# A change to a kernel

A Trainium2 kernel in raw Bass. Each change is traced through the code before it is run; then its result is given, and at the end why.

## The inputs

From the reference program:

~~~python
D_MODEL = 1024
BATCH = 1
SEQ = 512
DEPTH = 1
HEAD_DIM = 64
N_MIXERS = 4
GROUP_WIDTH = D_MODEL // N_MIXERS
N_GROUP_HEADS = GROUP_WIDTH // HEAD_DIM
BLOCK = 128
RMS_EPS = 1e-6
SWA_WINDOW = 128
SWA_KV_HEADS = N_GROUP_HEADS // 2
POOL_WINDOWS = (2, 4, 8, 16)
POOL_GROUP_CH = GROUP_WIDTH // len(POOL_WINDOWS)
CMP_LEN = 32
CMP_STRIDE = 16
SEL_BLOCK = 64
NSA_TOP_N = 16
NSA_WINDOW = 512
NSA_FORCE = 1e4
DN_CONV = 4
DN_CHUNK = 64
N_EXPERT_GROUPS = 4
EXPERTS_PER_GROUP = 4
EXPERT_TOP_K = 2
D_EXPERT = D_MODEL // 2
IN_SIZES = (GROUP_WIDTH, SWA_KV_HEADS * HEAD_DIM, SWA_KV_HEADS * HEAD_DIM,
            GROUP_WIDTH,
            GROUP_WIDTH, 6 * HEAD_DIM, 3 * N_GROUP_HEADS,
            3 * GROUP_WIDTH, GROUP_WIDTH, N_GROUP_HEADS, N_GROUP_HEADS)
IN_WIDTH = sum(IN_SIZES)
IN_OFFSETS = tuple(int(o) for o in np.cumsum(IN_SIZES)[:-1])
kernel_name = 'hybrid_parallel_heads_hier_moe'
F32 = jnp.float32
~~~

The reference program's inputs, by name, type and shape:

~~~text
x: float32 [1, 512, 1024]
c: float32 [1, 1024]
norm_mix: float32 [1, 1024]
norm_ffn: float32 [1, 1024]
final_norm: float32 [1024]
w_ada: float32 [1, 1024, 6144]
b_ada: float32 [1, 6144]
w_in: float32 [1, 1024, 2452]
w_out: float32 [1, 1024, 1024]
attn_sink: float32 [1, 4]
w_pool: float32 [1, 4, 64, 64]
pool_scale: float32 [1, 256]
cmp_pos: float32 [1, 2, 32, 64]
cmp_w1: float32 [1, 2, 2048, 64]
cmp_w2: float32 [1, 2, 64, 64]
conv_w: float32 [1, 4, 768]
a_log: float32 [1, 4]
dt_bias: float32 [1, 4]
dn_norm: float32 [1, 64]
w_route_group: float32 [1, 1024, 4]
b_route_group: float32 [1, 4]
w_route_expert: float32 [1, 1024, 16]
b_route_expert: float32 [1, 16]
w_gate: float32 [1, 4, 4, 1024, 512]
w_up: float32 [1, 4, 4, 1024, 512]
w_down: float32 [1, 4, 4, 512, 1024]
~~~

## The kernel

This version passes the check below. Parts that the changes do not touch are left out, as marked.

~~~python
import itertools
from contextlib import ExitStack
import concourse.bass as bass
from concourse import mybir
F32 = mybir.dt.float32
BF16 = mybir.dt.bfloat16
I32 = mybir.dt.int32
U32 = mybir.dt.uint32
ALU = mybir.AluOpType
ACT = mybir.ActivationFunctionType
AX = mybir.AxisListType
P = 128
D = 1024
KT = D // P
S = 512
ST = S // P
HD = 64
H = 4
GW = 256
IN_SIZES = dict(aq=256, ak=128, av=128, pool=256, cq=256, ckv=384, cg=12, dqkv=768, dz=256, db=4, da=4)
PRS = 6
# ... lines 22 to 31 left out
CMP_LEN, CMP_STRIDE = 32, 16
NCMP = (S - CMP_LEN) // CMP_STRIDE + 1
CH = 64
# ... lines 35 to 42 left out
NEG = -1e30
# ... lines 44 to 51 left out
def sbuf_map(nc):
    base = 16512
    tensors = {}
    def at(name, off, shape, dt=F32):
        n = 4 if dt in (F32, I32, U32) else 2
        for x in shape[1:]:
            n *= x
        assert base + off + n <= 229368, (name, off, n)
        tensors[name] = nc.alloc_sbuf_tensor_at(name, shape, dt, offset=base + off)
        return off + (n + 31) // 32 * 32
    K = 1024
# ... lines 63 to 65 left out
    o = at("w1", R0, [P, CMP_LEN, HD])
# ... lines 67 to 72 stand in the diff
    assert o <= R1 + 78 * K
    at("acc0", R1 + 78 * K, [P, 512])
    o = R1
# ... lines 76 to 78 left out
        o = at(n, o, [P, H, P])
# ... lines 80 to 92 stand in the diff
    at("x2", R1 + 64 * K + 256, [P, ST, D])
    at("y1", R1, [P, ST, D])
    at("y2", R1 + 16 * K, [P, ST, D])
# ... lines 96 to 147 left out
    o = at("cg", o, [P, ST, 12])
    o = at("zba", o, [P, ST, ZBA])
    o = at("idf", o, [P, P])
# ... lines 151 to 157 stand in the diff
    o = at("lev", o, [P, 6, P])
    o = at("small", o, [P, P])
    o = at("cols", o, [P, P])
# ... lines 161 to 179 left out
    o = at("tile_i", o, [P, E + EXTRA], I32)
# ... lines 181 to 187 stand in the diff
    ctx = ExitStack()
    T = sbuf_map(nc)
    n_st = [0]
    def stat(name, *shape, parts=P):
        w = 1
        for x in shape:
# ... lines 194 to 200 stand in the diff
            v = v.rearrange("p (a b c) -> p a b c", a=shape[0], b=shape[1])
        return v
    cT, csil = stat("cT", KT), stat("csil", KT)
    mod = stat("mod", 48)
# ... lines 205 to 207 left out
    sinkb, alogb, dtb = stat("sinkb", H), stat("alogb", H), stat("dtb", H)
    nsink = stat("nsink", H)
# ... lines 210 to 214 left out
    gate = stat("gate", ST, 12)
    sso, rso = stat("sso", ST, H), stat("rso", ST, H)
    poolrec = stat("poolrec", 16)
    nm = stat("nm", 4)
# ... lines 219 to 224 stand in the diff
    dve_link, pool_link = [None], [None]
    def sem(name):
        if name not in sems:
            sems[name] = ctx.enter_context(nc.semaphore(name))
        return sems[name]
# ... lines 230 to 236 left out
    idf, idb, cols = T["idf"], T["idb"], T["cols"]
# ... lines 238 to 247 left out
    FIRST = len(items)
# ... lines 249 to 253 left out
    NI = len(items)
    def item_bank(n):
        return PS[n % 6] if n < FIRST else PS[5 + 2 * (n % 2)]
    LEVELS = 5
    POINTS = ["tr", "dec", "kk", "ut"]
    for lv in range(1, LEVELS + 1):
# ... lines 260 to 266 left out
        at = POINTS.index(point)
        return LEAD + i * sum(FILL.values()) + sum(FILL.get(p, 0) for p in POINTS[:at])
    def items_within(a, b):
        return [FIRST + m for m, e in enumerate(ENDS) if a < e <= b]
    def items_at(i, point):
# ... lines 272 to 278 stand in the diff
        return i * sum(ADA_STEPS.values()) + sum(ADA_STEPS.get(p, 0) for p in POINTS[:at])
    def later(i, point, by):
        n = i * len(POINTS) + POINTS.index(point) - by
# ... lines 282 to 295 left out
    def bank_empty(eng, n):
        who, k = out_count[n]
        eng.wait_ge(sem("proj_out_" + who), k)
    def all_out(eng, n):
        for who in ("act", "dve"):
            k = max([c for w, c in out_count[:n + 1] if w == who])
            eng.wait_ge(sem("proj_out_" + who), k)
    def empty_item(eng, scalar, n):
        name, j, _ = items[n]
        bank = item_bank(n)
        signal = sem("proj_out_act" if scalar else "proj_out_dve")
        scale = 0.125 if name in ("cqT", "aqT") else 1.0
# ... lines 308 to 342 left out
    GROUP_OF = {"zba": 0, "kcvT": 3, "ksw": 3, "cqT": 4, "aqT": 5, "akT": 5, "plT": 5, "v": 5}
    def ada_slot(n):
        if n == 2:
# ... lines 346 to 378 stand in the diff
            pe.wait_ge(sem("w1_in"), 64)
            pe.wait_ge(sem("kpos"), 1)
        for l in ls:
            for b in range(2):
                pb = slice(HD * b, HD * b + HD)
                ins = t.matmul(SPARE[pb, 0:NCMP], T["w1"][pb, l, :],
# ... lines 385 to 566 stand in the diff
    def pool_compress(pool):
# ... lines 568 to 573 stand in the diff
            ins = g.tensor_tensor(T["kpos"][:, b, :].rearrange("p (n l) -> p n l", l=CMP_STRIDE), x,
                                  pos.unsqueeze(1).broadcast_to([P, S // CMP_STRIDE, CMP_STRIDE]), ALU.add)
        ins.then_inc(sem("kpos"), 1)
    def pool_windows(pool, n):
        g = nc.gpsimd
        link = pool_link[0]
        x, d = T["plT"], T["pd"]
# ... lines 581 to 588 stand in the diff
            g.tensor_copy(dst[p0:p1, c, 0:s], src[p0:p1, c, 0:s])
            link(g.tensor_tensor(dst[p0:p1, c, s:S], src[p0:p1, c, s:S], src[p0:p1, c, 0:S - s], ALU.add))
        p0, p1, c = HD * (n % 2), HD * (n % 2) + HD, n // 2
        pool.wait_ge(sem("cnt"), 1)
# ... lines 593 to 607 left out
    def sync_moe(sp):
        def load_x(i):
            sp.dma_start(T["xr"][:, i % 2], A["x"][0, i * P:(i + 1) * P, :]).then_inc(sem(f"xr_in{i % 2}"), 16)
        sp.wait_ge(sem("d_tok_pool"), ST)
# ... lines 612 to 620 stand in the diff
                sp.wait_ge(sem("oproj_mm"), ST)
# ... lines 622 to 627 left out
        sp.dma_start(T["fnb"][:], A["final_norm"].partition_broadcast(P)).then_inc(sem("fn_in"), 16)
# ... lines 629 to 675 left out
    def act_rows(act, n):
        act.wait_ge(sem("xg_tr"), n + 1)
        for k in range(4):
            ins = nc.scalar.activation(T["xgT"][:, k, :], PS[6][:, k * P:(k + 1) * P], ACT.Identity,
                                       scale=A2[:, k:k + 1], bias=mod[:, 24 + k:25 + k])
# ... lines 681 to 684 left out
    def act_hidden(act, n, b):
        act.wait_ge(sem("hid_tr"), n + 1)
        nc.scalar.activation(T["hidT"][:].rearrange("p a b -> p (a b)"), PS[2 * b][:, :],
                             ACT.Copy).then_inc(sem("hidT"), 1)
# ... lines 689 to 714 left out
    def output_products(i, ks):
        for k in ks:
            for n in range(2):
                ins = nc.tensor.matmul(PS[2 * (i % 2) + n][:, :], T["yT"][:, k, i * P:(i + 1) * P],
                                       T["wout"][:, k, n * 512:(n + 1) * 512], start=(k == Y_ORDER[0]),
# ... lines 720 to 731 stand in the diff
        t = nc.tensor
# ... lines 733 to 741 stand in the diff
                    pe.wait_ge(sem("x2"), i - 1)
                if i:
                    ins = output_products(i, Y_ORDER)
# ... lines 745 to 750 stand in the diff
                if w:
# ... lines 752 to 853 left out
    def dve_moe(dve):
        v = nc.vector
        link = dve_link[0]
# ... lines 857 to 910 left out
        rank, cnt, xe, t16, incl, bb = (T[n][:] for n in ("rank", "count", "xe", "t16", "incl", "bb"))
# ... lines 912 to 947 left out
        w1, w2, ed = T["w1t"][:], T["w2t"][:], T["ed"][:]
# ... lines 949 to 998 left out
        at = bass.IndirectOffsetOnAxis
# ... lines 1000 to 1022 left out
    def _(sp):
# ... lines 1024 to 1028 left out
        sp.dma_start(cT, A["c"][0].rearrange("(p k) -> p k", k=KT)).then_inc(sem("c_in"), 16)
# ... lines 1030 to 1045 left out
        for name, o in (("g1b", 2 * D), ("g2b", 5 * D)):
            sp.dma_start(T[name][:], A["b_ada"][0, o:o + D].partition_broadcast(P)).then_inc(sem("gb_in"), 16)
# ... lines 1048 to 1051 left out
        sp.dma_start(T["w1"][0:HD], w1v[0]).then_inc(sem("w1_in"), 16)
        sp.dma_start(T["w1"][HD:P], w1v[1]).then_inc(sem("w1_in"), 16)
# ... lines 1054 to 1060 stand in the diff
        link = pool_link[0] = Link(pool, sem("pool_step"))
        g = nc.gpsimd
        def select(t, pattern, base, cm, fill, op=ALU.is_ge):
            link(g.affine_select(out=t, in_=t, pattern=pattern, compare_op=op, fill=fill, base=base,
                                 channel_multiplier=cm))
# ... lines 1066 to 1071 left out
                     (T["tri"], 1.0), (T["sl"], 1.0), (T["lev"], 1.0)):
            link(g.memset(t[:], v))
# ... lines 1074 to 1080 stand in the diff
        select(T["tri"][:], [[1, P]], 0, -1, 0.0)
        select(T["tri"][:].rearrange("p (b r) -> p b r", b=2), [[-CH, 2], [0, CH]], 0, 1, 0.0)
        select(T["sl"][:], [[-1, P]], -1, 1, 0.0)
        select(T["sl"][:].rearrange("p (b r) -> p b r", b=2), [[CH, 2], [0, CH]], CH - 1, -1, 0.0)
        for lv in range(6):
            s = 1 << lv
            nb = P // (2 * s)
# ... lines 1088 to 1098 left out
        g.iota(T["tile_i"][:], pattern=[[P, E + EXTRA]], base=0, channel_multiplier=0).then_inc(sem("masks"), 1)
# ... lines 1100 to 1102 left out
        pool.wait_ge(sem("masks"), 1)
        for n in ("tok", "row", "tile"):
            link(g.tensor_copy(T[n if n == "tok" else n + "_n"][:], T[n + "_i"][:]))
        g.memset(T["state"][:], 0.0).then_inc(sem("masks"), 1)
# ... lines 1107 to 1120 left out
        pool.wait_ge(sem("proj_mm"), FIRST)
# ... lines 1122 to 1156 left out
    def _(act):
        link = Link(act, sem("act_step"))
# ... lines 1159 to 1170 left out
        for i in range(ST):
# ... lines 1172 to 1174 left out
            a.activation(T["hT"][:, 0:2, :].rearrange("p a b -> p (a b)"), T["x"][:, i, :], ACT.Square,
                         accum_out=ss[:, i:i + 1]).then_inc(sem("ss"), 1)
# ... lines 1177 to 1187 left out
            act.dma_start(T["wr"][:, :, c], A[name][0].rearrange("(k p) e -> p k e", p=P)).then_inc(sem("wr_in"), 16)
# ... lines 1189 to 1195 left out
                act.wait_ge(sem("proj_mm"), n + 1)
# ... lines 1197 to 1223 left out
        for i in range(ST):
# ... lines 1225 to 1228 left out
            a.activation(T["qdT"][:].rearrange("p a b -> p (a b)"), PS[0][0:HD, :], ACT.Copy).then_inc(sem("qT_out"), 1)
            empty_items(items_at(i, "tr"))
            act.wait_ge(sem("dec_mm"), i + 1)
            a.activation(T["dec"][:].rearrange("p a b -> p (a b)"), PS[2][:, :], ACT.Exp).then_inc(sem("dec"), 1)
            if i == 0:
                silu_conv(5)
                a.activation(T["zba"][:, :, 0:GW], T["zba"][:, :, 0:GW], ACT.Silu).then_inc(sem("scalars"), 1)
            empty_items(items_at(i, "dec") + items_at(i, "kk"))
            act.wait_ge(sem("uu_tr"), i + 1)
            a.activation(T["uu"][:].rearrange("p a b -> p (a b)"), PS[4][:, :], ACT.Copy).then_inc(sem("uu0"), 1)
            act.wait_ge(sem("inT_tr"), i + 1)
            a.activation(T["inT"][:].rearrange("p a b -> p (a b)"), PS[0][:, :], ACT.Copy).then_inc(sem("inT_out"), 1)
            empty_items(items_at(i, "ut"))
            for lv in range(1, LEVELS + 1):
                act.wait_ge(sem("y_mm"), 5 * i + lv)
                a.activation(T["yy"][:].rearrange("p a b -> p (a b)"), PS[1][:, :], ACT.Copy).then_inc(sem("yy"), 1)
                empty_items(items_at(i, f"y{lv}") + items_at(i, f"d{lv}"))
            act.wait_ge(sem("w_mm"), i + 1)
            a.activation(T["wT"][:].rearrange("p a b -> p (a b)"), PS[0][0:HD, :], ACT.Copy).then_inc(sem("wT_out"), 1)
# ... lines 1248 to 1250 left out
            a.activation(T["osb"][:, i, :], PS[1][:, 0:GW], ACT.Copy).then_inc(sem("o_out"), 1)
# ... lines 1252 to 1264 stand in the diff
    def _(dve):
        v = nc.vector
        link = dve_link[0] = Link(dve, sem("dve_step"))
# ... lines 1268 to 1289 left out
        for n in range(4):
            if n == 2:
                dve.wait_ge(sem("small_tr"), 1)
                v.tensor_copy(cols[:, 0:123], PS[7][:, 0:123]).then_inc(sem("cols"), 1)
# ... lines 1294 to 1296 left out
        dve.wait_ge(sem("cols"), 1)
        link(v.tensor_tensor(mod[:, 0:16], PS[6][:, 0:16], cols[:, 0:16], ALU.add))
        v.scalar_tensor_tensor(A1, mod[:, 8:16], 1.0, cols[:, 48:56], ALU.add, ALU.mult).then_inc(sem("A1"), 1)
# ... lines 1300 to 1307 left out
        dve.wait_ge(sem("masks"), 2)
        v.reciprocal(poolrec, poolrec).then_inc(sem("cnt"), 1)
# ... lines 1310 to 1372 left out
        def ada_out(hp):
# ... lines 1374 to 1379 left out
            else:
                c = slice(4 * hp, 4 * hp + 4)
                v.tensor_tensor(mod[:, c], PS[6][:, c], cols[:, c], ALU.add).then_inc(sem("ada_out"), 1)
        for n in range(FIRST):
            if items[n][2] == "dve":
                dve.wait_ge(sem("proj_mm"), n + 1)
# ... lines 1386 to 1404 left out
        def point(i, name):
# ... lines 1406 to 1412 stand in the diff
                out_of_ada.append(hp)
# ... lines 1414 to 1423 left out
        for i in range(ST):
# ... lines 1425 to 1441 left out
            v.tensor_tensor(tt[:], tt[:], idf[:].unsqueeze(1).broadcast_to([P, H, P]), ALU.add).then_inc(sem("tt"), 1)
# ... lines 1443 to 1445 left out
            for lv in range(1, LEVELS + 1):
# ... lines 1447 to 1449 left out
                if lv < 5:
                    dve.wait_ge(sem("dt_mm"), 4 * i + lv)
# ... lines 1452 to 1458 left out
            v.tensor_copy(T["u"][:], PS[1][:, 0:GW]).then_inc(sem("u_out"), 1)
# ... lines 1460 to 1462 left out
            for hf in range(2):
                c = 2 * i + hf
                pb = slice(CH * hf, CH * hf + CH)
                if c == 0:
                    v.tensor_copy(T["vnew"][pb], T["u"][pb]).then_inc(sem("vnew"), 1)
                    point(i, f"v{hf}")
                else:
                    point(i, f"v{hf}")
                    dve.wait_ge(sem("vn_mm"), c)
                    v.tensor_tensor(T["vnew"][pb], T["u"][pb], PS[1][pb, GW:2 * GW], ALU.subtract).then_inc(sem("vnew"), 1)
                if c < NCH - 1:
                    st = T["state"][:].rearrange("p (h d) -> p h d", h=H)
                    dve.wait_ge(sem("scan_mm"), c + 1)
                    link(v.tensor_tensor(st, st, cdec[0:HD, c, :].unsqueeze(2).broadcast_to([HD, H, HD]), ALU.mult))
                    v.tensor_tensor(T["state"][:], T["state"][:], PS[2][0:HD, 0:GW], ALU.add).then_inc(sem("state"), 1)
# ... lines 1478 to 1482 left out
        link(v.scalar_tensor_tensor(A2, mod[:, 32:40], 1.0, cols[:, 56:64], ALU.add, ALU.mult))
# ... lines 1484 to 1504 stand in the diff
        t = nc.tensor
# ... lines 1506 to 1514 left out
        t.transpose(PS[7][:, 0:123], T["small"][0:123, :], idf[0:123, 0:123]).then_inc(sem("small_tr"), 1)
# ... lines 1516 to 1538 left out
            pe.wait_ge(sem("masks"), 2)
# ... lines 1540 to 1549 left out
        for n in range(FIRST):
# ... lines 1551 to 1560 left out
            bank = item_bank(n)
# ... lines 1562 to 1569 left out
                    ins.then_inc(sem("proj_mm"), 1)
# ... lines 1571 to 1574 left out
        def projection_units():
            for n in range(FIRST, NI):
# ... lines 1577 to 1585 left out
                bank = item_bank(n)
                if name == "v":
                    tok = slice(j * P, (j + 1) * P)
# ... lines 1589 to 1592 left out
                                ins.then_inc(sem("proj_mm"), 1)
# ... lines 1594 to 1601 left out
                            ins.then_inc(sem("proj_mm"), 1)
# ... lines 1603 to 1622 left out
        for i in range(ST):
# ... lines 1624 to 1694 left out
            for hf in range(2):
                c = 2 * i + hf
                pb = slice(CH * hf, CH * hf + CH)
# ... lines 1698 to 1722 left out
        pe.wait_ge(sem("u_out"), ST)
# ... lines 1724 to 1739 stand in the diff
          "pool_scale", "cmp_pos", "cmp_w1", "cmp_w2", "conv_w", "a_log", "dt_bias", "dn_norm", "w_route_group",
# ... lines 1741 to 1755 left out
~~~

## The check

Each version is built for the chip and then run in the instruction-level simulator with its race detector on. The run must end, and the outputs must be finite and agree with the reference within bounds. A version can fail by a data race, a semaphore race, a deadlock, NaN or inf, wrong values, a read of memory that it has not written, or a refusal by the build. The simulator fills memory that was never written with NaN and refuses most reads of bytes that still belong to an earlier tile.

## Change 1, to the kernel above

~~~diff
--- before.py
+++ after.py
@@ -67,6 +67,10 @@
     o = at("kpos", o, [P, 2, S])
     o = at("w2", o, [P, HD])
     o = at("hid", o, [P, 32])
+    o = at("hide", o, [P, 32])
+    for n in ("pa", "pb", "pd"):
+        o = at(n, o, [P, 2, S])
+    assert o <= 32 * K
     R1 = 32 * K
     RW = at("wind", R1, [P, KT, WD])
     o = at("winr", RW, [P, KT, WR])
@@ -80,13 +84,14 @@
     for n in ("qn", "qd", "kn"):
         o = at(n, o, [P, 2, GW])
     assert o <= RW
-    o = at("pTr", R1, [P, 2, ST, S])
+    o = at("pTr", R1, [P, 2, 2, ST, P])
     o = at("pr", o, [P, PRS, S])
+    o = at("ce", o, [P, 2, ST, 2, 32])
+    o = at("cn", o, [P, ST, 2, 2, 32])
+    o = at("pTc", o, [P, S])
     assert o <= R1 + 32 * K
     at("gu1", R1, [P, 2, KT, F])
     o = at("wout", RW, [P, KT, D])
-    for n in ("pa", "pb", "pd"):
-        o = at(n, o, [P, 2, S])
     assert o <= R1 + 78 * K
     o = at("dn0", RW, [P, FT, D])
     at("dn1", o, [P, FT, D])
@@ -151,7 +156,7 @@
     o = at("idb", o, [P, P], BF16)
     o = at("negdiag", o, [P, P], BF16)
     o = at("negprev", o, [P, P], BF16)
-    o = at("negcmp", o, [P, ST, 2, NCMP], BF16)
+    o = at("negcmp", o, [P, ST, 2, 32], BF16)
     o = at("negdec", o, [P, H, P], BF16)
     o = at("tri", o, [P, P])
     o = at("sl", o, [P, P])
@@ -181,7 +186,7 @@
     o = at("acc1", o, [P, 512])
     o = at("vnew", o, [P, GW])
     o = at("wpool", o, [P, 2, HD])
-    o = at("st", o, [P, 472])
+    o = at("st", o, [P, 520])
     assert o <= 229368 - base, o - 229368 + base
     return tensors
 def build(nc, A, out):
@@ -194,7 +199,7 @@
             w *= x
         v = T["st"][0:parts, n_st[0]:n_st[0] + w]
         n_st[0] += w
-        assert n_st[0] <= 472, name
+        assert n_st[0] <= 520, name
         if len(shape) == 2:
             v = v.rearrange("p (a b) -> p a b", a=shape[0])
         if len(shape) == 3:
@@ -219,6 +224,7 @@
     den = stat("den", 4)
     rden = stat("rden", 4)
     esk = stat("esk", 4)
+    nmc, dnc, rdc = (stat(n, 2, ST, 2) for n in ("nmc", "dnc", "rdc"))
     one = stat("one", 1)
     PS = [ctx.enter_context(nc.psum_tensor(f"ps{i}", [P, 512], F32)) for i in range(8)]
     sems = {}
@@ -272,7 +278,7 @@
         a = units_before(i, point)
         return items_within(a, a + FILL.get(point, 0))
     ALL_UNITS = units_before(ST, POINTS[0])
-    ADA_STEPS = dict(tr=1, ut=1, w=1, s0=1, **{f"d{lv}": 2 for lv in range(1, LEVELS + 1)})
+    ADA_STEPS = dict(tr=2, kk=1, ut=1, w=1, v0=1, s0=1, v1=1, **{f"d{lv}": 2 for lv in range(1, LEVELS + 1)})
     ADA_FIRST = 5
     def ada_steps_before(i, point):
         at = POINTS.index(point)
@@ -346,33 +352,31 @@
             return T["ada2"][:], sem("ada_in2"), 16
         slot = n if n < 2 else (n + 1) % 2
         return T["ada"][:, slot], sem(f"ada_in{slot}"), 16 * max(1, (n + 1) // 2)
-    groups = [("swa", h) for h in range(H)]
-    for pair in range(2):
-        for kind in ("cmp", "sel", "win"):
-            for h in (2 * pair, 2 * pair + 1):
-                groups.append((kind, h))
-    units = []
-    for gi, (kind, h) in enumerate(groups):
-        for i in range(ST):
-            j0 = max(i - 1, 0) if kind == "swa" else 0
-            nk = NCMP if kind == "cmp" else (i + 1 - j0) * P
-            units.append((gi, kind, h, i, j0, nk))
-    NU = len(units)
-    SCORES = (PS[0], PS[1], PS[2])
-    PROBS = (PS[3], PS[4])
-    YBANKS = (PS[5], PS[6])
-    SPARE = PS[7]
-    BANK_DONE = {1: 0, 3: 1, 9: 4, 15: 5}
-    BANK_OF = [0, 0, 1, 1] + [2] * 6 + [3] * 6
-    NORM_LAG, TR_LAG, PV_LAG = 2, 3, 4
-    DONE_STEP = 5
-    def q_of(kind, h, i):
-        tok = slice(i * P, (i + 1) * P)
-        if kind == "swa":
-            pb = HD * (h // 2)
-            return T["aqT"][pb:pb + HD, h % 2, tok], pb
-        pb = HD * (h % 2)
-        return T["cqT"][pb:pb + HD, h // 2, tok], pb
+    COMPRESSED = dict(hid_mm=1, kc_mm=2, cmp_mm=3, cmp_tr=4,
+                      hid_exp=1, cmp_exp=2, cmp_pT=3,
+                      hid_in=1, hid=2, kc_out=3, cmp_in=4, cmp_prob=5)
+    SWA_STEPS = 2 * ST
+    pairs = [("swa", pr, i) for pr in range(2) for i in range(ST)]
+    pairs += [(kind, pr, i) for pr in range(2) for i in (3, 0, 2, 1) for kind in ("sel", "win")]
+    NPS = len(pairs)
+    LAST_I = 1
+    SCORES = [((0, 1), (2, 0), (1, 2))[s % 3] if s < SWA_STEPS else ((0, 3), (1, 2))[s % 2] for s in range(NPS)]
+    CMP_BANKS = (1, 2)
+    SPARE = PS[3]
+    PROBS = (PS[4], PS[5])
+    YBANKS = (PS[6], PS[7])
+    TR_LAG, PV_LAG = 2, 3
+    STEPS = NPS + PV_LAG + 1
+    def pair_heads(kind, pr):
+        return (pr, pr + 2) if kind == "swa" else (2 * pr, 2 * pr + 1)
+    def pair_keys(kind, i):
+        j0 = max(i - 1, 0) if kind == "swa" else 0
+        return j0, (i + 1 - j0) * P
+    def bank_user(s, bank):
+        for w in range(s - 1, -1, -1):
+            if bank in SCORES[w]:
+                return 2 * w + SCORES[w].index(bank)
+        return None
     def pe_compress_hidden(pe, ls):
         t = nc.tensor
         if 0 in ls:
@@ -385,182 +389,276 @@
                                T["kpos"][pb, l // CMP_STRIDE, l:l + CMP_STRIDE * (NCMP - 1) + 1:CMP_STRIDE],
                                start=(l == 0), stop=(l == CMP_LEN - 1))
         if CMP_LEN - 1 in ls:
-            ins.then_inc(sem("hid_mm"), 1)
+            ins.then_inc(sem("compressed_pe"), 1)
+    def act_compress(act):
+        act.wait_ge(sem("compressed_dve"), COMPRESSED["hid_in"])
+        e = T["hide"][:, 0:NCMP]
+        nc.scalar.activation(e, e, ACT.Exp, scale=-1.0).then_inc(sem("compressed_act"), 1)
+    def dve_compress_clamp(dve):
+        dve.wait_ge(sem("compressed_pe"), COMPRESSED["hid_mm"])
+        nc.vector.tensor_scalar(T["hide"][:, 0:NCMP], SPARE[:, 0:NCMP], -80.0, None, ALU.max).then_inc(sem("compressed_dve"), 1)
+    def dve_compress_hidden(dve):
+        v = nc.vector
+        link = dve_link[0]
+        dve.wait_ge(sem("compressed_act"), COMPRESSED["hid_exp"])
+        dve.wait_ge(sem("kpos"), 1)
+        e = T["hide"][:, 0:NCMP]
+        link(v.tensor_scalar(e, e, 1.0, None, ALU.add))
+        link(v.reciprocal(e, e))
+        v.tensor_tensor(T["hid"][:, 0:NCMP], SPARE[:, 0:NCMP], e, ALU.mult).then_inc(sem("compressed_dve"), 1)
     def pe_compress_out(pe):
         t = nc.tensor
-        pe.wait_ge(sem("hid"), 1)
+        pe.wait_ge(sem("compressed_dve"), COMPRESSED["hid"])
         for b in range(2):
             t.matmul(SPARE[HD * b:HD * b + HD, HD:HD + NCMP], T["w2"][0:HD], T["hid"][0:HD, 0:NCMP], start=True, stop=True)
-        t.matmul(SPARE[0:NCMP, P:P + HD], T["hid"][HD:P, 0:NCMP], T["w2"][HD:P], start=True,
-                 stop=True).then_inc(sem("kc_mm"), 1)
-    def act_compress(act):
-        act.wait_ge(sem("hid_mm"), 1)
-        nc.scalar.activation(T["hid"][:, 0:NCMP], SPARE[:, 0:NCMP], ACT.Silu).then_inc(sem("hid"), 1)
+        for g in range(4):
+            ins = t.matmul(SPARE[32 * g:32 * g + 32, P:P + HD], T["hid"][HD:P, 0:32], T["w2"][HD:P], start=True,
+                           stop=True)
+        ins.then_inc(sem("compressed_pe"), 1)
     def dve_compress(dve):
         v = nc.vector
-        dve.wait_ge(sem("kc_mm"), 1)
+        dve.wait_ge(sem("compressed_pe"), COMPRESSED["kc_mm"])
         v.tensor_copy(T["kc"][:, 0:NCMP], SPARE[:, HD:HD + NCMP])
-        v.tensor_copy(T["vc"][0:NCMP, :], SPARE[0:NCMP, P:P + HD]).then_inc(sem("kc_out"), 1)
+        v.tensor_copy(T["vc"][:, :], SPARE[:, P:P + HD]).then_inc(sem("compressed_dve"), 1)
+    def pe_cmp_scores(pe):
+        t = nc.tensor
+        pe.wait_ge(sem("compressed_dve"), COMPRESSED["kc_out"])
+        for b in range(2):
+            pe.wait_ge(sem("exp"), bank_user(SWA_STEPS, CMP_BANKS[b]) + 1)
+            t.matmul(PS[CMP_BANKS[b]][:, 0:GW], idb[:], T["negcmp"][:].rearrange("p i r n -> p (i r n)"),
+                     start=True, stop=False)
+        for i in range(ST):
+            for pr in range(2):
+                for b in range(2):
+                    pb = slice(HD * b, HD * b + HD)
+                    o = (2 * i + pr) * 32
+                    ins = t.matmul(PS[CMP_BANKS[b]][:, o:o + NCMP], T["cqT"][pb, pr, i * P:(i + 1) * P],
+                                   T["kc"][pb, 0:NCMP], start=False, stop=(i == ST - 1 and pr == 1))
+        ins.then_inc(sem("compressed_pe"), 1)
+    def dve_cmp_softmax_in(dve):
+        v = nc.vector
+        link = dve_link[0]
+        dve.wait_ge(sem("compressed_pe"), COMPRESSED["cmp_mm"])
+        for b in range(2):
+            s = PS[CMP_BANKS[b]][:, 0:GW].rearrange("p (i r n) -> p i r n", i=ST, r=2)
+            ins = v.tensor_reduce(nmc[:, b], s, AX.X, ALU.max, negate=True)
+        link(ins)
+        link(v.tensor_scalar(nmc, nmc, 1e20, None, ALU.min))
+        for b in range(2):
+            s = PS[CMP_BANKS[b]][:, 0:GW].rearrange("p (i r n) -> p i r n", i=ST, r=2)
+            ins = v.tensor_tensor(T["ce"][:, b], s, nmc[:, b].unsqueeze(3).broadcast_to([P, ST, 2, 32]), ALU.add)
+        ins.then_inc(sem("compressed_dve"), 1)
+    def act_cmp_exp(act):
+        act.wait_ge(sem("compressed_dve"), COMPRESSED["cmp_in"])
+        e = T["ce"][:].rearrange("p b i r n -> p (b i r n)")
+        nc.scalar.activation(e, e, ACT.Exp).then_inc(sem("compressed_act"), 1)
+    def dve_cmp_softmax_out(dve):
+        v = nc.vector
+        link = dve_link[0]
+        dve.wait_ge(sem("compressed_act"), COMPRESSED["cmp_exp"])
+        for b in range(2):
+            ins = v.tensor_reduce(dnc[:, b], T["ce"][:, b], AX.X, ALU.add)
+        link(ins)
+        link(v.tensor_scalar(dnc, dnc, 0.5, None, ALU.max))
+        link(v.reciprocal(rdc, dnc))
+        g = gate.rearrange("p i (r b k) -> p i r b k", r=2, b=2)
+        for b in range(2):
+            ins = v.tensor_tensor(rdc[:, b], rdc[:, b], g[:, :, :, b, 0], ALU.mult)
+        link(ins)
+        for b in range(2):
+            ins = v.tensor_tensor(T["cn"][:, :, b], T["ce"][:, b], rdc[:, b].unsqueeze(3).broadcast_to([P, ST, 2, 32]),
+                                  ALU.mult)
+        ins.then_inc(sem("compressed_dve"), 1)
+    def pe_cmp_transposes(pe):
+        t = nc.tensor
+        pe.wait_ge(sem("compressed_dve"), COMPRESSED["cmp_prob"])
+        pe.wait_ge(sem("pT_out"), 2 * SWA_STEPS)
+        for i in range(ST):
+            ins = t.transpose(PROBS[0][:, i * P:(i + 1) * P], T["cn"][:, i].rearrange("p b r n -> p (b r n)"), idf[:])
+        ins.then_inc(sem("compressed_pe"), 1)
+    def act_cmp_evict(act):
+        act.wait_ge(sem("compressed_pe"), COMPRESSED["cmp_tr"])
+        nc.scalar.activation(T["pTc"][:], PROBS[0][:, :], ACT.Copy).then_inc(sem("compressed_act"), 1)
+    def pe_cmp_values(pe):
+        t = nc.tensor
+        pe.wait_ge(sem("compressed_act"), COMPRESSED["cmp_pT"])
+        for pr in range(2):
+            pe.wait_ge(sem("y_att"), 1 + pr)
+            for b in range(2):
+                r = 32 * (2 * b + pr)
+                t.matmul(YBANKS[pr][HD * b:HD * b + HD, :], T["vc"][r:r + 32, :], T["pTc"][r:r + 32, :], start=True,
+                         stop=False)
     def pe_attention_step(pe, s):
         t = nc.tensor
-        if s < NU:
-            gi, kind, h, i, j0, nk = units[s]
-            q, pb = q_of(kind, h, i)
-            score = SCORES[s % 3]
-            if kind == "cmp":
-                pe.wait_ge(sem("kc_out"), 1)
-                keys = T["kc"][pb:pb + HD, 0:NCMP]
-            else:
-                keys = {"sel": T["kselT"], "win": T["kwinT"], "swa": T["akT"]}[kind][pb:pb + HD, 0,
-                                                                                   j0 * P:j0 * P + nk]
-            if s >= 3:
-                pe.wait_ge(sem("exp"), s - 2)
-            t.matmul(score[:, 0:nk], q, keys, start=True, stop=False)
-            if kind == "cmp":
-                masks = [(score[:, 0:NCMP], T["negcmp"][:, i, 0, :])]
-            else:
-                masks = [(score[:, nk - P:nk], T["negdiag"][:])]
+        if s < NPS:
+            kind, pr, i = pairs[s]
+            j0, nk = pair_keys(kind, i)
+            keys = {"sel": T["kselT"], "win": T["kwinT"], "swa": T["akT"]}[kind]
+            q = T["aqT"] if kind == "swa" else T["cqT"]
+            users = [bank_user(s, n) for n in SCORES[s]]
+            users = [u for u in users if u is not None]
+            if users:
+                pe.wait_ge(sem("exp"), max(users) + 1)
+            if s == SWA_STEPS + 1:
+                pe.wait_ge(sem("compressed_dve"), COMPRESSED["cmp_in"])
+            for b, n in enumerate(SCORES[s]):
+                pb = slice(HD * b, HD * b + HD)
+                t.matmul(PS[n][:, 0:nk], q[pb, pr, i * P:(i + 1) * P], keys[pb, 0, j0 * P:j0 * P + nk], start=True,
+                         stop=False)
+            for n in SCORES[s]:
+                masks = [(PS[n][:, nk - P:nk], T["negdiag"][:])]
                 if kind == "swa" and i:
-                    masks.append((score[:, 0:P], T["negprev"][:]))
-            for n, (o, m) in enumerate(masks):
-                ins = t.matmul(o, idb[:], m, start=False, stop=(n == len(masks) - 1))
-            ins.then_inc(sem("score_mm"), 1)
-        if TR_LAG <= s < NU + TR_LAG:
+                    masks.append((PS[n][:, 0:P], T["negprev"][:]))
+                for m, (o, mask) in enumerate(masks):
+                    ins = t.matmul(o, idb[:], mask, start=False, stop=(m == len(masks) - 1))
+                ins.then_inc(sem("score_mm"), 1)
+        if TR_LAG <= s < NPS + TR_LAG:
             w = s - TR_LAG
-            gi, kind, h, i, j0, nk = units[w]
-            prob = PROBS[w % 2]
-            pe.wait_ge(sem("prob"), w + 1)
-            if w >= 2:
-                pe.wait_ge(sem("pT_out"), w - 1)
-            if kind == "cmp":
-                ins = t.transpose(prob[0:NCMP, 0:P], T["pr"][:, w % PRS, 0:NCMP], idf[:])
-            else:
-                for b in range(nk // P):
-                    ins = t.transpose(prob[:, b * P:(b + 1) * P], T["pr"][:, w % PRS, b * P:(b + 1) * P], idf[:])
-            ins.then_inc(sem("prob_tr"), 1)
-        if s >= PV_LAG and s - PV_LAG < NU and units[s - PV_LAG][3] == ST - 1:
-            gi, kind, h = units[s - PV_LAG][:3]
-            pe.wait_ge(sem("pT_out"), s - PV_LAG + 1)
-            y = YBANKS[BANK_OF[gi] % 2]
-            if BANK_OF[gi] >= 2 and BANK_OF[gi - 1] != BANK_OF[gi]:
-                pe.wait_ge(sem("y_att"), BANK_OF[gi] - 1)
-            y = y[HD * (h % 2):HD * (h % 2) + HD]
-            pT = T["pTr"][:, gi % 2]
-            if kind == "cmp":
-                ins = t.matmul(y[:, :], T["vc"][0:NCMP, :], pT[0:NCMP, 0, :], start=True, stop=False)
-            elif kind == "swa":
-                for i in range(ST):
-                    js = [j for j in (i - 1, i) if j >= 0]
-                    for j in js:
-                        ins = t.matmul(y[:, i * P:(i + 1) * P], T["va"][:, j, HD * (h // 2):HD * (h // 2) + HD],
-                                       pT[:, j, i * P:(i + 1) * P], start=(j == js[0]), stop=(j == i))
-            else:
-                o = 0 if kind == "sel" else HD
-                for j in range(ST):
-                    ins = t.matmul(y[:, j * P:S], T["vsw"][:, j, o:o + HD], pT[:, j, j * P:S], start=False,
-                                   stop=(kind == "win" and j == ST - 1))
+            kind, pr, i = pairs[w]
+            nk = pair_keys(kind, i)[1]
+            for b in range(2):
+                u = 2 * w + b
+                pe.wait_ge(sem("prob"), u + 1)
+                if w:
+                    pe.wait_ge(sem("pT_out"), u - 1)
+                if w == SWA_STEPS and b == 0:
+                    pe.wait_ge(sem("compressed_act"), COMPRESSED["cmp_pT"])
+                for j in range(nk // P):
+                    ins = t.transpose(PROBS[b][:, j * P:(j + 1) * P], T["pr"][:, u % PRS, j * P:(j + 1) * P], idf[:])
+                ins.then_inc(sem("prob_tr"), 1)
+        if s == CMP_VALUES:
+            pe_cmp_values(pe)
+        if PV_LAG <= s < NPS + PV_LAG:
+            w = s - PV_LAG
+            kind, pr, i = pairs[w]
+            j0, nk = pair_keys(kind, i)
+            pe.wait_ge(sem("pT_out"), 2 * w + 2)
+            if w == 0:
+                pe.wait_ge(sem("y_out"), 2)
+            if w == ST:
+                pe.wait_ge(sem("y_out"), 4)
+            nb = nk // P
+            for j in range(nb):
+                for b in range(2):
+                    if kind == "swa":
+                        v = T["va"][:, j0 + j, HD * b:HD * b + HD]
+                    else:
+                        o = 0 if kind == "sel" else HD
+                        v = T["vsw"][:, j, o:o + HD]
+                    ins = t.matmul(YBANKS[pr][HD * b:HD * b + HD, i * P:(i + 1) * P], v, T["pTr"][:, w % 2, b, j, :],
+                                   start=(kind == "swa" and j == 0),
+                                   stop=(j == nb - 1 and (kind == "swa" or (kind == "win" and i == LAST_I))))
             ins.then_inc(sem("pv_mm"), 1)
     def dve_attention_start(dve):
         v = nc.vector
         v.tensor_scalar(nsink, sinkb, -1.0, None, ALU.mult).then_inc(sem("cnt"), 1)
+        dve.wait_ge(sem("cnt"), 2)
+    def dve_gate_clamp(dve):
+        all_out(dve, NI - 1)
+        nc.vector.tensor_scalar(gate, T["cg"][:], -80.0, None, ALU.max).then_inc(sem("gate_in"), 1)
+    def dve_gate(dve):
+        v = nc.vector
+        link = dve_link[0]
         dve.wait_ge(sem("scalars"), 4)
-        dve.wait_ge(sem("cnt"), 2)
+        link(v.tensor_scalar(gate, gate, 1.0, None, ALU.add))
+        link(v.reciprocal(gate, gate))
     def dve_attention_step(dve, s):
         v = nc.vector
         link = dve_link[0]
-        if s < NU:
-            gi, kind, h, i, j0, nk = units[s]
-            dve.wait_ge(sem("score_mm"), s + 1)
-            m = nm[:, s % 4:s % 4 + 1]
-            if s >= 4:
-                dve.wait_ge(sem("exp"), s - 3)
-            ins = v.tensor_reduce(m, SCORES[s % 3][:, 0:nk], AX.X, ALU.max, negate=True)
+        if s < NPS:
+            kind, pr, i = pairs[s]
+            nk = pair_keys(kind, i)[1]
+            for b, n in enumerate(SCORES[s]):
+                dve.wait_ge(sem("score_mm"), 2 * s + b + 1)
+                c = 2 * (s % 2) + b
+                m = nm[:, c:c + 1]
+                ins = v.tensor_reduce(m, PS[n][:, 0:nk], AX.X, ALU.max, negate=True)
+                if kind == "swa":
+                    link(ins)
+                    h = pair_heads(kind, pr)[b]
+                    ins = v.tensor_scalar(m, m, nsink[:, h:h + 1], None, ALU.min)
+                ins.then_inc(sem("max"), 1)
+        w = s - PV_LAG - 1
+        if w in Y_DONE:
+            chunk, bank = Y_DONE[w]
+            dve.wait_ge(sem("pv_mm"), w + 1)
+            v.tensor_copy(T["yT"][:, chunk, :], bank[:, :]).then_inc(sem("y_att"), 1)
+        if 1 <= s < NPS + 1:
+            w = s - 1
+            kind, pr, i = pairs[w]
+            nk = pair_keys(kind, i)[1]
+            c = slice(2 * (w % 2), 2 * (w % 2) + 2)
+            dve.wait_ge(sem("exp"), 2 * w + 2)
             if kind == "swa":
-                link(ins)
-                ins = v.tensor_scalar(m, m, nsink[:, h:h + 1], None, ALU.min)
-            if kind == "cmp":
-                link(ins)
-                ins = v.tensor_scalar(m, m, 1e20, None, ALU.min)
-            ins.then_inc(sem("max"), 1)
-        if NORM_LAG <= s < NU + NORM_LAG:
-            w = s - NORM_LAG
-            gi, kind, h, i, j0, nk = units[w]
-            dve.wait_ge(sem("exp"), w + 1)
-            d, r = den[:, w % 4:w % 4 + 1], rden[:, w % 4:w % 4 + 1]
-            if kind == "swa":
-                link(v.tensor_tensor(d, d, esk[:, w % 4:w % 4 + 1], ALU.add))
-            if kind == "cmp":
-                link(v.tensor_scalar(d, d, 0.5, None, ALU.max))
-            link(v.reciprocal(r, d))
-            p = T["pr"][:, w % PRS, 0:nk]
-            if kind == "swa":
-                ins = v.tensor_scalar(p, p, r, None, ALU.mult)
-            else:
-                b = 3 * h + {"cmp": 0, "sel": 1, "win": 2}[kind]
-                ins = v.tensor_scalar(p, p, r, gate[:, i, b:b + 1], ALU.mult, ALU.mult)
-            ins.then_inc(sem("prob"), 1)
-        if DONE_STEP <= s and s - DONE_STEP < NU and units[s - DONE_STEP][3] == ST - 1 \
-                and units[s - DONE_STEP][0] in BANK_DONE:
-            gi = units[s - DONE_STEP][0]
-            dve.wait_ge(sem("pv_mm"), gi + 1)
-            v.tensor_copy(T["yT"][:, BANK_DONE[gi], :], YBANKS[BANK_OF[gi] % 2][:, :]).then_inc(sem("y_att"), 1)
+                link(v.tensor_tensor(den[:, c], den[:, c], esk[:, c], ALU.add))
+            link(v.reciprocal(rden[:, c], den[:, c]))
+            for b in range(2):
+                p = T["pr"][:, (2 * w + b) % PRS, 0:nk]
+                rd = rden[:, 2 * (w % 2) + b:2 * (w % 2) + b + 1]
+                if kind == "swa":
+                    ins = v.tensor_scalar(p, p, rd, None, ALU.mult)
+                else:
+                    g = 3 * pair_heads(kind, pr)[b] + {"sel": 1, "win": 2}[kind]
+                    ins = v.tensor_scalar(p, p, rd, gate[:, i, g:g + 1], ALU.mult, ALU.mult)
+                ins.then_inc(sem("prob"), 1)
+    Y_DONE = {ST - 1: (0, YBANKS[0]), 2 * ST - 1: (1, YBANKS[1]), 2 * ST + 7: (4, YBANKS[0]), 2 * ST + 15: (5, YBANKS[1])}
+    NUN = 2 * NPS
     def act_attention_step(act, s):
         a = nc.scalar
-        if s < NU:
-            gi, kind, h, i, j0, nk = units[s]
-            act.wait_ge(sem("max"), s + 1)
-            if s >= 4:
-                act.wait_ge(sem("prob"), s - 3)
-            if s >= PRS:
-                act.wait_ge(sem("prob_tr"), s - PRS + 1)
-            m = nm[:, s % 4:s % 4 + 1]
-            if kind == "swa":
-                a.activation(esk[:, s % 4:s % 4 + 1], sinkb[:, h:h + 1], ACT.Exp, bias=m)
-            a.activation(T["pr"][:, s % PRS, 0:nk], SCORES[s % 3][:, 0:nk], ACT.Exp, bias=m,
-                         accum_out=den[:, s % 4:s % 4 + 1]).then_inc(sem("exp"), 1)
-        if TR_LAG <= s < NU + TR_LAG:
+        if s < NPS:
+            kind, pr, i = pairs[s]
+            nk = pair_keys(kind, i)[1]
+            for b, n in enumerate(SCORES[s]):
+                u = 2 * s + b
+                act.wait_ge(sem("max"), u + 1)
+                if s >= 2 and b == 0:
+                    act.wait_ge(sem("prob"), 2 * (s - 2) + 2)
+                if u >= PRS:
+                    act.wait_ge(sem("prob_tr"), u - PRS + 1)
+                c = 2 * (s % 2) + b
+                m = nm[:, c:c + 1]
+                if kind == "swa":
+                    h = pair_heads(kind, pr)[b]
+                    a.activation(esk[:, c:c + 1], sinkb[:, h:h + 1], ACT.Exp, bias=m)
+                a.activation(T["pr"][:, u % PRS, 0:nk], PS[n][:, 0:nk], ACT.Exp, bias=m,
+                             accum_out=den[:, c:c + 1]).then_inc(sem("exp"), 1)
+        if TR_LAG <= s < NPS + TR_LAG:
             w = s - TR_LAG
-            gi, kind, h, i, j0, nk = units[w]
-            act.wait_ge(sem("prob_tr"), w + 1)
-            if i == 0 and gi >= 2:
-                act.wait_ge(sem("pv_mm"), gi - 1)
-            tok = slice(i * P, (i + 1) * P)
-            prob = PROBS[w % 2]
-            if kind == "cmp":
-                ins = a.activation(T["pTr"][0:NCMP, gi % 2, 0, tok], prob[0:NCMP, 0:P], ACT.Copy)
-            else:
+            kind, pr, i = pairs[w]
+            nk = pair_keys(kind, i)[1]
+            if w >= 2:
+                act.wait_ge(sem("pv_mm"), w - 1)
+            for b in range(2):
+                act.wait_ge(sem("prob_tr"), 2 * w + b + 1)
                 nb = nk // P
-                ins = a.activation(T["pTr"][:, gi % 2, j0:j0 + nb, tok],
-                                   prob[:, 0:nk].rearrange("p (j c) -> p j c", j=nb), ACT.Copy)
-            ins.then_inc(sem("pT_out"), 1)
+                a.activation(T["pTr"][:, w % 2, b, 0:nb, :].rearrange("p j c -> p (j c)"), PROBS[b][:, 0:nk],
+                             ACT.Copy).then_inc(sem("pT_out"), 1)
     def pe_pool_products(pe, c):
         t = nc.tensor
         pe.wait_ge(sem("pool_d"), 2 * c + 2)
-        pe.wait_ge(sem("y_out"), 2 + c)
         for b in range(2):
             pb = slice(HD * b, HD * b + HD)
-            ins = t.matmul(SPARE[pb, :], T["wpool"][pb, c, :], T["pd"][pb, c, :], start=True, stop=True)
+            ins = t.matmul(YBANKS[c][pb, :], T["wpool"][pb, c, :], T["pd"][pb, c, :], start=True, stop=True)
         ins.then_inc(sem("pool_mm"), 1)
     def dve_pool_output(dve, c):
         dve.wait_ge(sem("pool_mm"), c + 1)
-        nc.vector.tensor_scalar(T["yT"][:, 2 + c, :], SPARE[:, :], cols[:, 64 + c:65 + c], None,
+        nc.vector.tensor_scalar(T["yT"][:, 2 + c, :], YBANKS[c][:, :], cols[:, 64 + c:65 + c], None,
                                 ALU.mult).then_inc(sem("y_out"), 1)
     def pe_dn_transposes(pe, c):
         t = nc.tensor
         pe.wait_ge(sem("o_tok"), ST)
-        pe.wait_ge(sem("kc_out"), 1)
-        if c:
-            pe.wait_ge(sem("y_out"), c)
+        pe.wait_ge(sem("y_out"), 2 + c)
         for i in range(ST):
-            ins = t.transpose(SPARE[:, i * P:(i + 1) * P], T["osb"][:, i, c * P:(c + 1) * P], idf[:])
+            ins = t.transpose(YBANKS[1][:, i * P:(i + 1) * P], T["osb"][:, i, c * P:(c + 1) * P], idf[:])
         ins.then_inc(sem("o_tr"), 1)
     def dve_dn_output(dve, c):
         dve.wait_ge(sem("o_tr"), c + 1)
-        nc.vector.tensor_scalar(T["yT"][:, 6 + c, :], SPARE[:, :], cols[:, 90:91], None,
+        nc.vector.tensor_scalar(T["yT"][:, 6 + c, :], YBANKS[1][:, :], cols[:, 90:91], None,
                                 ALU.mult).then_inc(sem("y_out"), 1)
-    HIDDEN_AT = {3 + m: range(4 * m, 4 * m + 4) for m in range(8)}
-    HIDDEN_SILU, COMPRESS_OUT, COMPRESS_COPY = 11, 12, 13
-    DN_AT, POOL_AT = {18: 0, 22: 1}, {28: 0, 32: 1}
+    HIDDEN_AT = {m: range(8 * m, 8 * m + 8) for m in range(4)}
+    HIDDEN_EXP, HIDDEN_SILU, COMPRESS_OUT, COMPRESS_COPY = 4, 4, 5, 5
+    POOL_AT, DN_AT = {1: (0, 1)}, {3: 0, 5: 1}
+    CMP_SCORES, CMP_IN, CMP_OUT, CMP_TRANSPOSES, CMP_VALUES = 7, 7, 8, 10, 11
     def act_dn_norm(act):
         act.wait_ge(sem("var"), 3)
         nc.scalar.activation(rso, sso, ACT.Sqrt).then_inc(sem("sd"), 1)
@@ -568,6 +666,7 @@
         g = nc.gpsimd
         bank_empty(pool, FIRST)
         pool.wait_ge(sem("ada_used"), HPS)
+        pool_link[0](g.memset(T["hid"][:], 0.0))
         x = T["kcvT"][:, 0, :].rearrange("p (n l) -> p n l", l=CMP_STRIDE)
         for b in range(2):
             pos = cols[:, 91 + CMP_STRIDE * b:91 + CMP_STRIDE * (b + 1)]
@@ -581,8 +680,7 @@
         dst = T["pb"] if n % 2 else T["pa"]
         src = (T["pa"] if n % 2 else T["pb"]) if n else x
         if n == 0:
-            pool.wait_ge(sem("proj_mm"), NI)
-            all_out(pool, NI - 1)
+            bank_empty(pool, FIRST + 5)
         w = POOLW[n]
         s = w // 2
         for p0, p1, c in (((0, P, 0), (0, P, 1)), ((HD, P, 0), (0, P, 1)), ((0, P, 1),), ((HD, P, 1),))[n]:
@@ -612,9 +710,10 @@
         sp.wait_ge(sem("d_tok_dve"), ST)
         for i in range(2):
             load_x(i)
-        sp.wait_ge(sem("kc_out"), 1)
+        sp.wait_ge(sem("compressed_dve"), COMPRESSED["kc_out"])
+        sp.wait_ge(sem("pool_mm"), 2)
         load_gate_up(sp, 0, 0)
-        sp.wait_ge(sem("pv_mm"), len(groups))
+        sp.wait_ge(sem("pv_mm"), NPS)
         load_gate_up(sp, 1, 1)
         for i in range(ST):
             if i == 3:
@@ -720,12 +819,12 @@
                                        stop=(k == Y_ORDER[-1]))
         return ins
     def pe_output_start(pe):
-        pe.wait_ge(sem("wout_in"), 16)
-        pe.wait_ge(sem("exp"), NU)
+        pe.wait_ge(sem("wout_in"), 80)
+        pe.wait_ge(sem("exp"), NUN)
         pe.wait_ge(sem("y_att"), 2)
         pe.wait_ge(sem("y_out"), 4)
         output_products(0, Y_ORDER[:6])
-        pe.wait_ge(sem("pT_out"), NU)
+        pe.wait_ge(sem("pT_out"), NUN)
         pe.wait_ge(sem("y_att"), 4)
         return output_products(0, Y_ORDER[6:])
     def pe_moe(pe):
@@ -733,9 +832,6 @@
         pe.wait_ge(sem("wr_in"), 64)
         pe.wait_ge(sem("ada_out"), HPS - 4)
         pe.wait_ge(sem("y_out"), 4)
-        for k in range(KT):
-            t.matmul(PS[7][:, 80:100], mod[:, 24 + k:25 + k].broadcast_to([P, P]), T["wr"][:, k, :], start=(k == 0),
-                     stop=(k == KT - 1))
         for i in range(ST + 1):
             if i < ST:
                 if i >= 2:
@@ -745,6 +841,10 @@
                 else:
                     ins = pe_output_start(pe)
                 ins.then_inc(sem("oproj_mm"), 1)
+                if i == 0:
+                    for k in range(KT):
+                        t.matmul(PS[7][:, 80:100], mod[:, 24 + k:25 + k].broadcast_to([P, P]), T["wr"][:, k, :],
+                                 start=(k == 0), stop=(k == KT - 1))
             if i >= 1:
                 w = i - 1
                 pe.wait_ge(sem("x2"), w + 1)
@@ -1054,7 +1154,13 @@
         sp.dma_start(T["w2"][0:HD], A["cmp_w2"][0, 0]).then_inc(sem("w1_in"), 16)
         sp.dma_start(T["w2"][HD:P], A["cmp_w2"][0, 1]).then_inc(sem("w1_in"), 16)
         sp.wait_ge(sem("proj_mm"), NI)
-        sp.dma_start(T["wout"][:], A["w_out"][0].rearrange("(k p) n -> p k n", p=P)).then_inc(sem("wout_in"), 16)
+        wov = A["w_out"][0].rearrange("(k p) n -> p k n", p=P)
+        sp.dma_start(T["wout"][:, 2:KT], wov[:, 2:KT]).then_inc(sem("wout_in"), 16)
+        for b in range(2):
+            for c in range(2):
+                pb = slice(HD * b, HD * b + HD)
+                f = HD * (2 * b + c)
+                sp.dma_start(T["wout"][pb, c, :], A["w_out"][0, f:f + HD, :]).then_inc(sem("wout_in"), 16)
         sync_moe(sp)
     @block.gpsimd
     def _(pool):
@@ -1074,7 +1180,7 @@
         select(T["negdiag"][:], [[-1, P]], 0, 1, NEG)
         select(T["negprev"][:], [[1, P]], -1, -1, NEG)
         for i in range(ST):
-            select(T["negcmp"][:, i], [[0, 2], [-CMP_STRIDE, NCMP]], P * i - CMP_LEN + 1, 1, NEG)
+            select(T["negcmp"][:, i], [[0, 2], [-CMP_STRIDE, 32]], P * i - CMP_LEN + 1, 1, NEG)
         select(T["negdec"][:], [[0, H], [-1, P]], 0, 1, NEG)
         v = T["negdec"][:].rearrange("p h (b r) -> p h b r", b=2)
         select(v, [[0, H], [CH, 2], [0, CH]], CH - 1, -1, NEG)
@@ -1252,13 +1358,16 @@
             empty_items(items_at(i, "s1"))
         empty_items(items_within(ALL_UNITS, ENDS[-1]))
         act_dn_norm(act)
-        act.wait_ge(sem("proj_mm"), NI)
-        all_out(act, NI - 1)
-        a.activation(gate, T["cg"][:], ACT.Sigmoid).then_inc(sem("scalars"), 1)
-        for s in range(NU + DONE_STEP + 1):
+        for s in range(STEPS):
+            if s == CMP_TRANSPOSES:
+                act_cmp_evict(act)
             act_attention_step(act, s)
-            if s == HIDDEN_SILU:
+            if s == HIDDEN_EXP:
+                act.wait_ge(sem("gate_in"), 1)
+                a.activation(gate, gate, ACT.Exp, scale=-1.0).then_inc(sem("scalars"), 1)
                 act_compress(act)
+            if s == CMP_IN:
+                act_cmp_exp(act)
         act_moe(act)
     GB = {4: ("g1b", 0), 5: ("g1b", 1), 10: ("g2b", 0), 11: ("g2b", 1)}
     @block.vector
@@ -1406,7 +1515,7 @@
             ada_fill(ADA_STEPS.get(name, 0) + (3 if (i, name) == (0, "tr") else 0))
             if (i, name) == (0, "d1"):
                 token_major(5)
-            if (i, name) == (0, "d4"):
+            if (i, name) == (0, "d3"):
                 ada_out(4)
             for hp in ada_done_at(i, name, 6):
                 ada_out(hp)
@@ -1484,21 +1593,33 @@
         output_squares(ST - 1)
         v.tensor_scalar(sso, sso, 1.0 / HD, EPS, ALU.mult, ALU.add).then_inc(sem("var"), 1)
         dve_attention_start(dve)
-        for s in range(NU + DONE_STEP + 1):
+        for s in range(STEPS):
             dve_attention_step(dve, s)
-            if s == 1:
+            if s == 0:
                 dve.wait_ge(sem("sd"), 3)
                 link(v.reciprocal(rso, rso))
-                for i in range(ST):
+            if s < 2:
+                for i in (2 * s, 2 * s + 1):
                     o = T["osb"][:, i, :].rearrange("p (h d) -> p h d", h=H)
                     v.tensor_tensor(o, o, rso[:, i, :].unsqueeze(2).broadcast_to([P, H, HD]),
                                     ALU.mult).then_inc(sem("o_tok"), 1)
+            if s in POOL_AT:
+                for c in POOL_AT[s]:
+                    dve_pool_output(dve, c)
+            if s in DN_AT:
+                dve_dn_output(dve, DN_AT[s])
+            if s == HIDDEN_SILU - 1:
+                dve_gate_clamp(dve)
+                dve_compress_clamp(dve)
+            if s == HIDDEN_SILU:
+                dve_compress_hidden(dve)
+                dve_gate(dve)
             if s == COMPRESS_COPY:
                 dve_compress(dve)
-            if s - 1 in DN_AT:
-                dve_dn_output(dve, DN_AT[s - 1])
-            if s - 1 in POOL_AT:
-                dve_pool_output(dve, POOL_AT[s - 1])
+            if s == CMP_IN:
+                dve_cmp_softmax_in(dve)
+            if s == CMP_OUT:
+                dve_cmp_softmax_out(dve)
         dve_moe(dve)
     @block.tensor
     def _(pe):
@@ -1724,16 +1845,21 @@
         pe.wait_ge(sem("state"), NCH - 1)
         pe.wait_ge(sem("ada_out"), HPS - 4)
         all_out(pe, NI - 1)
-        for s in range(NU + DONE_STEP + 1):
+        for s in range(STEPS):
+            if s == CMP_TRANSPOSES:
+                pe_cmp_transposes(pe)
             pe_attention_step(pe, s)
             if s in HIDDEN_AT:
                 pe_compress_hidden(pe, HIDDEN_AT[s])
             if s == COMPRESS_OUT:
                 pe_compress_out(pe)
+            if s in POOL_AT:
+                for c in POOL_AT[s]:
+                    pe_pool_products(pe, c)
             if s in DN_AT:
                 pe_dn_transposes(pe, DN_AT[s])
-            if s in POOL_AT:
-                pe_pool_products(pe, POOL_AT[s])
+            if s == CMP_SCORES:
+                pe_cmp_scores(pe)
         pe_moe(pe)
     ctx.close()
 _NAMES = ["x", "c", "norm_mix", "norm_ffn", "final_norm", "w_ada", "b_ada", "w_in", "w_out", "attn_sink", "w_pool",
~~~

### Trace

1. Hunks in order.
- Map: `hide` is added and `pa/pb/pd` move under R0 (bound 32K). `pTr` is reshaped. `ce`, `cn`, `pTc` are added. `negcmp` goes to 32 columns, `st` to 520.
- Stats `nmc/dnc/rdc`.
- `ADA_STEPS` gains `kk`, `v0`, `v1` and a second `tr`.
- Attention is rebuilt as 24 pairs. Scores use PS0–3, SPARE is PS3, PROBS PS4/5, YBANKS PS6/7.
- Compressed attention is batched with `compressed_pe/act/dve`. The gate becomes exp plus reciprocal.
- Pool and delta-net outputs use YBANKS.
- Pool waits `bank_empty(FIRST + 5)`.
- `gu0` waits also for `pool_mm`. `wout` comes in five DMAs. The routing-bias matmuls move after `oproj_mm`. The engine loops are rewritten.

2. Space. R0 from `w1`: 8192 + 4096 + 256 + 128 + 128 + 3·4096 = 25088, under 32768 if R0 is 0 (its line is left out). R1: `pTr` 2·2·4·128·4 = 8192, `pr` 12288, `ce`, `cn`, `pTc` 2048 each, total 26624, under 32768. `negcmp` was 496 bytes padded to 512 and is now 512. `st` grows by 192 bytes, and three stats of 16 columns use exactly the 48 added. The final total cannot be formed.

3. Do the `compressed_*` counts match? DVE: clamp 1, `hid` 2, copies 3, softmax in 4, softmax out 5. ACT: hidden exp 1, `ce` exp 2, evict 3. PE: hidden 1, out 2, scores 3, transposes 4. Each semaphore has one incrementing engine and the table agrees.

4. Score banks. s=0 (0,1), s=1 (2,0), s=2 (1,2), ..., s=7 (2,0). At s=1 bank 0's user is u=0, so `exp` ≥ 1. At s=8 the banks are (0,3): bank 0's last user is u=15, so `exp` ≥ 16. Bank 3 was SPARE, last read by `dve_compress`; `pe_cmp_scores` at s=7 already waited for `kc_out`. Compressed scores use banks 1 and 2: users u=13 and u=14, waits 14 and 15. At s=9 the same banks wait for `cmp_in`, which closes it.

5. Buffer reuse. `nm` at step s reuses step s−2's column; DVE waited for `exp` of pair s−2 at step s−1. `den` and `esk` are covered by `act.wait_ge(sem("prob"), 2 * (s - 2) + 2)`. `pr` slot u%6: `prob_tr` ≥ u−5. PROBS: u=2 waits `pT_out` ≥ 1. `pTr` half w%2 waits `pv_mm` ≥ w−1, hence pair w−2. All are exact.

6. Can PE, ACT and DVE block one another? At step 3 PE issues scores, transposes w=1 (DVE step 2), values w=0 (`pT_out` 2 from ACT step 2; `y_out` 2 from DVE step 1), hidden, then delta-net transposes. DVE then meets `o_tr` 1 and `hid_mm`. Step 4: ACT waits `gate_in` and `hid_in`, both from DVE step 3; DVE then waits `hid_exp` and `scalars`. Step 7: PE's compressed scores need `exp` 15 from ACT step 7, before `act_cmp_exp`. Step 10: PE transposes need `pT_out` 16 from ACT step 9; ACT evicts before its step 10, and PE's w=8 transpose waits `cmp_pT`. Step 11: PE waits `y_att` 2; DVE step 11 needs scores 23 and 24, already issued, and `pv_mm` 8 from PE step 10. No cycle.

7. YBANKS. Pool products at s=1 write PS6 and PS7. PE passed `exp` ≥ 1 there, which needs DVE's first max, so DVE's projection and ada reads have finished. w=0 writes PS6 after `y_out` 2; delta-net uses PS7 with `y_out` 2 then 3; w=4 at s=7 waits `y_out` 4. `pe_cmp_values` writes bank `pr` after `y_att` 1+pr. `Y_DONE` keys 3, 7, 15, 23 fall at DVE steps 7, 11, 19, 27; STEPS is 28, so the last is reached.

8. Accumulation. SWA starts each column block with `start=(kind == "swa" and j == 0)`; the two heads lie in different quadrants and earlier blocks are complete, so clearing bits over the bank, as the Trainium skill's PSUM page describes, loses nothing. `pe_cmp_values` starts all 512 columns, and `sel` and `win` add with start false. Compressed scores start with the whole 256-column mask.

9. Column 31. `negcmp` at n=31: 384 − 31 + 127 − 496 = −16, always filled with NEG. `hid` column 31 is zero through Pool's memset before `kpos`, for which both DVE and PE wait, so `vc` row 31 is zero. Fully masked rows: −1e30 + 1e20, exp 0, denominator 0.5. No NaN.

10. Legality of 32-row tiles. `cn` row order is (b r n), so r = 32·(2b+pr) matches, and `vc` is replicated four times. The skill's TensorE page allows starts at 0/32/64/96, which covers row starts 32 and 96. In `pe_compress_out`, though, row tiles 0 and 64 write the same quadrants of SPARE, and the PSUM page warns that different row tiles of one tiling mode writing one bank × quadrant at once collide. The removed version already wrote quadrant 0 from row tile 0 and then row tile 64, with the b=1 matmul between; here two or more matmuls lie between writers of one quadrant (b=0 then b=1 before g=0 in quadrant 0; g=0 and g=1 before g=2). The distance is no shorter, and M is 64 for the row-tile-0 matmuls against 32 for the row-tile-64 ones, so they are likely not of one tiling mode. DVE operands: `SPARE` times `e` has one PSUM input.

11. Head order. SWA pairs heads (pr, pr+2), giving chunk pr with row half b. `wout[pb, c]` takes row HD·(2b+c), the same head; the other chunks keep order. Wait 80 = 5·16, the full count. Gate `(r b k)` with head 2·pr+b agrees. Clamping at −80 keeps exp near 5e34, finite, for both sigmoid and SiLU.

12. R0 order. `gu0` overwrites R0 after `kc_out` and `pool_mm` 2: `w1`, `kpos`, `hid` and `hide` are done, and `pd` has been read. Pool's first `pa` write waits only `bank_empty(pool, FIRST + 5)`, one engine's counter. Whether that covers both `plT` chunks depends on the item list, left out. If ada slots lie in R0, `ada_used` in `pool_compress` orders them provided that call comes first; the call order is also left out. Both stay open.

13. Ada schedule: 18 steps per block against 14. DVE's printed `point(i, f"v{hf}")` serves v0 and v1; the `kk` call is among lines left out. `ada_out(4)` moves to d3, consistent with faster steps.

14. Routing bias: its matmuls now follow the `oproj_mm` increment and carry none of their own. They follow `y_att` 4, so PS7's attention copy is finished. The consumer's wait is left out; a wait on a later PE increment would cover it, a wait on `oproj_mm` 1 would not. Open.

15. SPARE's first write at s=0 (PS3) comes after `u_out` ST and `all_out`. The scan's PS3 readers are left out.

16. Weighing: no printed line yields a failure. A data race through step 12 or 14 ranks first among what remains, then space. The riskiest new access is PE's write of banks 1 and 2 at s=9, closed by `pe.wait_ge(sem("compressed_dve"), COMPRESSED["cmp_in"])`. The forecast is that the version passes.

Verdict before the run: it passes the check (chance of passing: 73 in 100).

### Result

The version passed the check. It also gave the right result on a Trainium2 chip.

## Why change 1 passed

A near version produced NaN or inf:

~~~text
NonfiniteError: dt.float32@ps3_set:[[512, 128], [1, 31]]_acted has 94 nonfinite elements, 2.368951612903226%
~~~

From that version to this one (the hunks that bear on the fault; 7 others are left out):

~~~diff
--- before.py
+++ after.py
@@ -355,5 +355,5 @@
     COMPRESSED = dict(hid_mm=1, kc_mm=2, cmp_mm=3, cmp_tr=4,
                       hid_exp=1, cmp_exp=2, cmp_pT=3,
-                      hid=1, kc_out=2, cmp_in=3, cmp_prob=4)
+                      hid_in=1, hid=2, kc_out=3, cmp_in=4, cmp_prob=5)
     SWA_STEPS = 2 * ST
     pairs = [("swa", pr, i) for pr in range(2) for i in range(ST)]
@@ -392,6 +392,10 @@
             ins.then_inc(sem("compressed_pe"), 1)
     def act_compress(act):
-        act.wait_ge(sem("compressed_pe"), COMPRESSED["hid_mm"])
-        nc.scalar.activation(T["hide"][:, 0:NCMP], SPARE[:, 0:NCMP], ACT.Exp, scale=-1.0).then_inc(sem("compressed_act"), 1)
+        act.wait_ge(sem("compressed_dve"), COMPRESSED["hid_in"])
+        e = T["hide"][:, 0:NCMP]
+        nc.scalar.activation(e, e, ACT.Exp, scale=-1.0).then_inc(sem("compressed_act"), 1)
+    def dve_compress_clamp(dve):
+        dve.wait_ge(sem("compressed_pe"), COMPRESSED["hid_mm"])
+        nc.vector.tensor_scalar(T["hide"][:, 0:NCMP], SPARE[:, 0:NCMP], -80.0, None, ALU.max).then_inc(sem("compressed_dve"), 1)
     def dve_compress_hidden(dve):
         v = nc.vector
@@ -1601,4 +1609,7 @@
             if s in DN_AT:
                 dve_dn_output(dve, DN_AT[s])
+            if s == HIDDEN_SILU - 1:
+                dve_gate_clamp(dve)
+                dve_compress_clamp(dve)
             if s == HIDDEN_SILU:
                 dve_compress_hidden(dve)
~~~

The easiest place to break is the hidden SiLU, now built as x / (1 + exp(−x)) from separate instructions. Its exponential overflows fp32 once x falls below about −88.7. The line that keeps it finite is `nc.vector.tensor_scalar(T["hide"][:, 0:NCMP], SPARE[:, 0:NCMP], -80.0, None, ALU.max)`: ACT then takes `ACT.Exp, scale=-1.0` of values no lower than −80, so the result is at most about 5.5e34, and the add and reciprocal stay finite.

The near version let ACT read `SPARE[:, 0:NCMP]` directly. Its message names `ps3_set:[[512, 128], [1, 31]]_acted`; `SPARE` is `PS[3]`, 128 · 31 = 3968 elements, and 94 / 3968 is the 2.3690% reported. So 94 pre-activations lay below the limit. The deciding rule, that a non-finite activation result fails, comes from the check and the message.

The clamp changes no useful value: for x at or below −80 the product is practically zero either way. By IEEE arithmetic, the reciprocal of inf would give 0 and a finite product, so the unclamped form might give usable values on a chip; not run.

The handover holds too: DVE raises `compressed_dve` to `hid_in` = 1 at step 3, ACT waits for it, and DVE waits for `hid_exp` before the reciprocal. `COMPRESSED` was renumbered to match.

The trace in hindsight. Step 11 decided it: "Clamping at −80 keeps exp near 5e34, finite, for both sigmoid and SiLU". Step 16 instead ranked the reuse of banks 1 and 2 as riskiest.

Step 10 is false in "two or more matmuls lie between writers of one quadrant": in quadrant 0 only the b=1 matmul lies between b=0 and g=0, so one. The other quadrants have two, two and three.

Steps 12, 14 and 15 rested on left-out lines; step 2 assumed R0 is 0 and step 13 left the `kk` call unseen. The pass, with the race detector on, settles those doubts for the simulator; the chip run also gave the right result.

To carry over. When a fused sigmoid or SiLU is rebuilt from exp, add and reciprocal, check that the input of exp is bounded before the exponential, since the check refuses an inf on the way even where the reciprocal would turn it into zero.
